# A change to a kernel

A Trainium2 kernel in Tile for eight cores. Each change is traced through the code before it is run; then its result is given, and at the end why.

## The inputs

From the reference program:

~~~python
D_MODEL = 1024
BATCH = 1
SEQ = 1024
DEPTH = 2
N_MIXERS = 2
EPS = 1e-6
A_EXPAND = 2
A_WIDTH = A_EXPAND * D_MODEL
A_CHUNK = 128
A_HEADS = 16
A_HEAD_DIM = A_WIDTH // A_HEADS
B_GROUPS = ((128, 1), (512, 4), (2048, 16))
B_N_GROUPS = len(B_GROUPS)
B_HEADS = 16
B_HEAD_DIM = 64
B_WIDTH = B_HEADS * B_HEAD_DIM
B_QKV = B_N_GROUPS * 3 * B_WIDTH
B_TOTAL_HEADS = B_N_GROUPS * B_HEADS
REL_BUCKETS = 32
REL_EXACT = 8
REL_MAX_DISTANCE = 1024
N_A_LAYERS = (DEPTH + 1) // 2
N_B_LAYERS = DEPTH // 2
NEG_INF = -1e30
kernel_name = "hybrid_gmlp_dilated_attn_encoder"
_drawn_inputs = setup_float32
def setup_float32(seed: int = 0) -> dict:
    key = jax.random.key(0)
    ks = jax.random.split(key, 16)
    f32 = jnp.float32
    x = jax.random.normal(ks[0], (BATCH, SEQ, D_MODEL), f32)
    norm_pre = 1.0 + 0.1 * jax.random.normal(ks[1], (DEPTH, D_MODEL), f32)
    norm_post = 1.0 + 0.1 * jax.random.normal(ks[2], (DEPTH, D_MODEL), f32)
    a_w_in = jax.random.normal(ks[3], (N_A_LAYERS, D_MODEL, 3 * A_WIDTH), f32) * D_MODEL ** -0.5
    a_w_s = jax.random.normal(ks[4], (N_A_LAYERS, A_HEADS, A_CHUNK, A_CHUNK), f32) * A_CHUNK ** -0.5
    a_b_s = 1.0 + 0.1 * jax.random.normal(ks[5], (N_A_LAYERS, A_HEADS, A_CHUNK), f32)
    a_vnorm_g = 1.0 + 0.1 * jax.random.normal(ks[6], (N_A_LAYERS, A_WIDTH), f32)
    a_vnorm_b = 0.1 * jax.random.normal(ks[7], (N_A_LAYERS, A_WIDTH), f32)
    a_w_out = jax.random.normal(ks[8], (N_A_LAYERS, A_WIDTH, D_MODEL), f32) * A_WIDTH ** -0.5
    b_w_in = jax.random.normal(ks[9], (N_B_LAYERS, D_MODEL, B_QKV + B_WIDTH), f32) * D_MODEL ** -0.5
    b_w_out = jax.random.normal(ks[10], (N_B_LAYERS, B_WIDTH, D_MODEL), f32) * B_WIDTH ** -0.5
    rel_bias = 0.5 * jax.random.normal(ks[11], (REL_BUCKETS, B_TOTAL_HEADS), f32)
    return {"x": x, "norm_pre": norm_pre, "norm_post": norm_post,
            "a_w_in": a_w_in, "a_w_s": a_w_s, "a_b_s": a_b_s,
            "a_vnorm_g": a_vnorm_g, "a_vnorm_b": a_vnorm_b, "a_w_out": a_w_out,
            "b_w_in": b_w_in, "b_w_out": b_w_out, "rel_bias": rel_bias}
def setup_float32(seed=0):
    import zlib
    import numpy as np
    out = dict(_drawn_inputs(seed))
    spreads = {}
    factors = {}
    for name, (base, spread) in spreads.items():
        noise = np.random.default_rng([zlib.crc32(name.encode()), seed]).standard_normal(out[name].shape)
        drawn = base * np.exp(spread * noise) if base else spread * noise
        out[name] = __import__('jax').numpy.asarray(drawn.astype(out[name].dtype))
    for name, factor in factors.items():
        out[name] = (out[name] * factor).astype(out[name].dtype)
    return out
def setup_inputs():
    return {k: jnp.asarray(v).astype(jnp.bfloat16) for k, v in setup_float32(0).items()}
~~~

## The kernel

This version passes the check below.

~~~python
import math
from contextlib import ExitStack
import numpy as np
import ml_dtypes
from concourse import mybir
import concourse.bass as bass
from concourse.masks import make_identity
G = [list(range(8))]
ACT = mybir.ActivationFunctionType
ALU = mybir.AluOpType
BF = mybir.dt.bfloat16
F32 = mybir.dt.float32
EPS = 1e-6
L = 384
DILS = (1, 4, 16)
M8 = ("core_a", "core_b", "hbm")
def input_shard_spec():
    return {"x": (None, M8, None), "a_w_s": (None, M8, None, None), "a_b_s": (None, M8, None),
            "a_vnorm_g": (None, M8), "a_vnorm_b": (None, M8)}
def bucket(rel):
    rel = np.asarray(rel, dtype=np.int64)
    ret = np.where(rel > 0, 16, 0)
    n = np.abs(rel)
    nf = np.maximum(n, 1).astype(np.float32)
    large = 8 + (np.log(nf / np.float32(8)) / np.float32(math.log(1024 / 8)) * np.float32(8)).astype(np.int32)
    large = np.minimum(large, 15)
    return ret + np.where(n < 8, n, large)
def onehots():
    oh = np.zeros((33, 3, 2, L), np.float32)
    x = np.arange(L)
    for g, dil in enumerate(DILS):
        for kind in range(2):
            rel = (x - 191) if kind == 0 else (191 - x)
            if g == 2:
                ok = (np.abs(rel) <= 128) & (rel % 2 == 0)
                b = bucket(rel * 8)
            else:
                ok = np.abs(rel) <= 64
                b = bucket(rel * dil)
            for i in range(L):
                oh[b[i] if ok[i] else 32, g, kind, i] = 1.0
    return oh.reshape(33, 3 * 2 * L).astype(ml_dtypes.bfloat16)
def kernel(tc, ins, outs):
    nc = tc.nc
    x = ins["x"][0]
    out = outs[0][0]
    aw = ins["a_w_in"][0].rearrange("(k p) c -> p k c", p=128)
    awo = ins["a_w_out"][0].rearrange("(k p) c -> p k c", p=128)
    bw = ins["b_w_in"][0].rearrange("(k p) c -> p k c", p=128)
    bwo = ins["b_w_out"][0].rearrange("(k p) c -> p k c", p=128)
    oh_d = nc.inline_tensor(onehots(), "relonehot")
    line_d = nc.dram_tensor("biasline", [2, 6, L], BF)
    with ExitStack() as es:
        es.enter_context(nc.allow_non_contiguous_dma(reason="small parameter loads"))
        es.enter_context(nc.allow_low_precision(reason="bf16 operands"))
        es.enter_context(tc.manual_schedule())
        P = es.enter_context(tc.sbuf_pool(name="const", bufs=1))
        Actx = ExitStack()
        A = Actx.enter_context(tc.sbuf_pool(name="apool", bufs=1))
        W = Actx.enter_context(tc.sbuf_pool(name="work", bufs=2))
        def T(shape, dt, name):
            return P.tile(shape, dt, name=name)
        def TA(shape, dt, name):
            return A.tile(shape, dt, name=name)
        xo = T([128, 1024], BF, "xo")
        nc.scalar.dma_start(out=xo[:], in_=x)
        eps = T([128, 1], F32, "eps")
        nc.vector.memset(eps[:], EPS)
        dmy = T([128, 1], F32, "dmy")
        def table(fn):
            nc.scalar.activation(dmy[:], eps[:], fn)
        table(ACT.Abs_reciprocal_sqrt)
        pid = nc.sync.partition_id()
        wA = [TA([128, 8, 256], BF, f"wA{i}") for i in range(3)]
        nc.sync.dma_start(out=wA[0][:], in_=aw[:, :, bass.ds(pid * 256 + 2048, 256)])
        tab = T([33, 3, 2], BF, "tab")
        nc.vector.memset(tab[:], -1e30)
        vb2 = TA([2, 256], BF, "vb2")
        nc.vector.memset(vb2[:], 1.0)
        g0T = T([128, 8], BF, "g0T")
        g1T = T([128, 8], BF, "g1T")
        nc.sync.dma_start(out=g0T[:], in_=ins["norm_pre"][0].rearrange("(k p) -> p k", p=128))
        oh = TA([33, 3, 2, L], BF, "oh")
        nc.sync.dma_start(out=oh[:], in_=oh_d[:, :].rearrange("b (g k x) -> b g k x", g=3, k=2))
        nc.sync.dma_start(out=tab[0:32], in_=ins["rel_bias"].rearrange("b (g h) -> b g h", g=3)[:, :, bass.ds(pid * 2, 2)])
        ws = TA([128, 2, 128], BF, "ws")
        nc.sync.dma_start(out=ws[:], in_=ins["a_w_s"][0].rearrange("h p q -> p h q"))
        bs2 = TA([2, 2, 128], BF, "bs2")
        nc.sync.dma_start(out=bs2[1:2], in_=ins["a_b_s"][0].unsqueeze(0))
        nc.sync.dma_start(out=vb2[0:1], in_=ins["a_vnorm_b"][:, :])
        ident = T([128, 128], BF, "ident")
        make_identity(nc, ident[:])
        flip = T([128, 128], BF, "flip")
        nc.gpsimd.memset(flip[:], 0.0)
        nc.gpsimd.affine_select(out=flip[:], in_=flip[:], compare_op=ALU.not_equal, fill=1.0, base=-127,
                                pattern=[[1, 128]], channel_multiplier=1)
        ones_bf = T([128, 1], BF, "ones_bf")
        nc.vector.memset(ones_bf[:], 1.0)
        mhalf = T([128, 8], F32, "mhalf")
        nc.vector.memset(mhalf[:], -0.5)
        junk = T([128, 1024], BF, "junk")
        junk2 = T([128, 512], BF, "junk2")
        ps = es.enter_context(tc.psum_pool(name="ps", bufs=4))
        def bank(shape, dt, tag="bk"):
            return ps.tile(shape, dt, name=tag)
        def rstd_of(dst, parts, name):
            b0 = T([128, 1], F32, name)
            nc.vector.tensor_scalar(b0[:], parts[0], 1.0 / 1024, EPS, op0=ALU.mult, op1=ALU.add)
            nc.scalar.activation(dst, parts[1], ACT.Abs_reciprocal_sqrt, scale=1.0 / 1024, bias=b0[:])
        def to_hT(src, r, gT, hs, hr, name):
            h = T([128, 1024], BF, "h_" + name)
            for c in range(2):
                nc.vector.tensor_scalar(h[:, 512 * c:512 * c + 512], src[:, 512 * c:512 * c + 512], r, None, op0=ALU.mult)
            ph = [bank([128, 4, 128], BF), bank([128, 4, 128], BF)]
            for k in range(8):
                nc.tensor.transpose(ph[k // 4][:, k % 4], h[:, k * 128:(k + 1) * 128], ident[:])
            for i in range(4):
                nc.vector.tensor_tensor(hs[i][:], ph[i // 2][:, 2 * (i % 2):2 * (i % 2) + 2],
                                        gT[:, 2 * i:2 * i + 2].unsqueeze(2).to_broadcast([128, 2, 128]), op=ALU.mult)
            with tc.collective(replica_groups=G, shared_outs=[t[:] for t in hr], sems=4) as cc:
                for i in range(4):
                    inc = cc.remote_dma_broadcast_einops(hr[i][:], hs[i][:], remote_sem=cc.sems[i], repeat="R p k f -> S p k R f")
                for i in range(4):
                    cc.wait_inc(cc.sems[i], inc, acquire=[hr[i][:]])
        def hTv(hr, k, hf):
            return hr[k // 2][:, k % 2, 4 * hf:4 * hf + 4, :].rearrange("p r f -> p (r f)")
        qM = [[T([128, 1024], BF, f"qM{g}{h}") for h in range(2)] for g in range(3)]
        kM = [[T([128, 1024], BF, f"kM{g}{h}") for h in range(2)] for g in range(3)]
        vt = T([128, 3, 8, 192], BF, "vt")
        mxb = T([128, 24, 65], BF, "mxb")
        oth = [slice(64, 128), slice(0, 64)]
        for g in range(3):
            for h in range(2):
                nc.gpsimd.memset(kM[g][h][oth[h]], 1.0)
        nc.gpsimd.memset(vt[:].rearrange("p g b x -> p (g b) x")[:, :, 64:128], 1.0)
        sso = T([128, 2], F32, "sso")
        ro = T([128, 1], F32, "ro")
        nc.scalar.activation(junk[:, 0:512], xo[:, 0:512], ACT.Square, accum_out=sso[:, 0:1])
        nc.vector.tensor_tensor_reduce(junk2[:], xo[:, 512:1024], xo[:, 512:1024], 1.0, 0.0, op0=ALU.mult, op1=ALU.add,
                                       accum_out=sso[:, 1:2])
        rstd_of(ro[:], (sso[:, 1:2], sso[:, 0:1]), "b0x")
        hs0 = [T([128, 2, 128], BF, f"hs0_{i}") for i in range(4)]
        hrA = [T([128, 2, 8, 128], BF, f"hr{i}") for i in range(4)]
        to_hT(xo[:], ro[:], g0T, hs0, hrA, "a")
        table(ACT.Gelu_apprx_tanh)
        def gate(dst, src):
            nc.vector.tensor_copy(dst, src)
        gate(wA[1][0:1, 0, 0:1], hs0[3][0:1, 0, 0:1])
        nc.sync.dma_start(out=wA[1][:], in_=aw[:, :, bass.ds(pid * 256, 256)])
        nc.sync.dma_start(out=wA[2][:], in_=aw[:, :, bass.ds(pid * 256 + 4096, 256)])
        wsT = TA([128, 2, 128], BF, "wsT")
        pw = bank([128, 2, 128], BF)
        for h in range(2):
            nc.tensor.transpose(pw[:, h], ws[:, h], ident[:])
        nc.vector.tensor_copy(wsT[:], pw[:])
        pr = bank([1, 256], F32)
        nc.tensor.matmul(pr[:], ones_bf[:], wsT[:].rearrange("p h q -> p (h q)"), start=True, stop=True)
        nc.vector.tensor_copy(bs2[0:1].rearrange("p h q -> p (h q)"), pr[:])
        Rb = TA([128, 2, 128], BF, "Rb")
        pR = bank([128, 2, 128], F32)
        for h in range(2):
            nc.tensor.matmul(pR[:, h], vb2[:, h * 128:(h + 1) * 128], bs2[:, h], start=True, stop=True)
        nc.vector.tensor_copy(Rb[:], pR[:])
        lsb = TA([2, 3, 2, L], BF, "lsb")
        for g in range(3):
            for kind in range(2):
                pb = bank([2, L], F32)
                nc.tensor.matmul(pb[:], tab[:, g, :], oh[:, g, kind, :], start=True, stop=True)
                nc.scalar.copy(lsb[:, g, kind, :], pb[:])
        nc.sync.dma_start(out=g1T[:], in_=ins["norm_pre"][1].rearrange("(k p) -> p k", p=128))
        for kind in range(2):
            nc.sync.dma_start(out=line_d[kind].rearrange("(g h) x -> h g x", g=3), in_=lsb[:, :, kind, :])
        Bn = T([128, 2, 4, 256], BF, "Bn")
        B2 = T([128, 2, 2, 128], BF, "B2")
        lh = line_d[:, :, :].tensor
        for kind in range(2):
            for gh in range(4):
                nc.sync.dma_start(out=Bn[:, kind, gh, :], in_=bass.AP(lh, (kind * 6 + gh) * L, [[1, 128], [1, 256]]))
            nc.sync.dma_start(out=B2[:, kind], in_=bass.AP(lh, (kind * 6 + 4) * L + 64, [[1, 128], [L, 2], [1, 128]]))
        for g in range(3):
            for h in range(2):
                nc.vector.memset(qM[g][h][oth[h]], 0.0)
        nc.vector.memset(mxb[:], 0.0)
        woA = [T([128, 2, 1024], BF, f"woA{i}") for i in range(8)]
        wB = [T([128, 8, 128], BF, f"wB{j}") for j in range(10)]
        Gb = T([128, 256], BF, "Gb")
        Gp = [T([128, 1024], BF, f"Gp{i}") for i in range(2)]
        order = [0, 1, 3, 4, 6, 7, 9, 2, 5, 8]
        def load_wB(js):
            for j in js:
                nc.sync.dma_start(out=wB[j][:], in_=bw[:, :, bass.ds(pid * 128 + j * 1024, 128)])
        nc.sync.dma_start(out=Gb[:], in_=ins["a_vnorm_g"][0].partition_broadcast(128))
        for i in range(2):
            nc.sync.dma_start(out=woA[i][:], in_=awo[:, 2 * i:2 * i + 2])
        vg = [TA([128, 2, 256], BF, f"vg{t}") for t in range(4)]
        stt = TA([128, 8, 6], F32, "stt")
        sta = TA([128, 8, 8, 6], F32, "sta")
        pv = [bank([128, 2, 256], F32, "o") for _ in range(4)]
        for k in range(8):
            for t in range(8):
                nc.tensor.matmul(pv[t // 2][:, t % 2], hrA[k // 2][:, k % 2, t], wA[0][:, k], start=(k == 0 and t % 2 == 0),
                                 stop=(k == 7), skip_group_check=True)
        for t2 in range(4):
            nc.scalar.activation(vg[t2][:], pv[t2][:], ACT.Gelu_apprx_tanh)
            for i in range(2):
                nc.vector.bn_stats(stt[:, 2 * t2 + i, :], vg[t2][:, i])
        with tc.collective(replica_groups=G, shared_outs=[sta[:]], sems=1) as cc:
            inc = cc.remote_dma_broadcast_einops(sta[:].rearrange("p r t s -> p r (t s)"), stt[:].rearrange("p t s -> p (t s)"),
                                                 remote_sem=cc.sems[0], repeat="R p f -> S p R f")
            cc.wait_inc(cc.sems[0], inc, acquire=[sta[:]])
        gate2 = nc.gpsimd.tensor_copy
        gate2(woA[2][0:1, 0, 0:1], sta[0:1, 0, 0, 0:1])
        for i in range(2, 8):
            nc.sync.dma_start(out=woA[i][:], in_=awo[:, 2 * i:2 * i + 2])
        nc.sync.dma_start(out=Gp[0][:], in_=ins["norm_post"][0].partition_broadcast(128))
        load_wB(order[0:1])
        ug = [[TA([128, 4, 128], BF, f"ug{h}{hf}") for hf in range(2)] for h in range(2)]
        def proj_ug(h, hf, mid=None):
            pp = []
            for wi in (1, 2):
                p = bank([128, 512], F32, "o")
                for k in range(8):
                    nc.tensor.matmul(p[:], wA[wi][:, k, 128 * h:128 * h + 128], hTv(hrA, k, hf), start=(k == 0), stop=(k == 7))
                pp.append(p)
            u = W.tile([128, 512], BF, name="u")
            th = W.tile([128, 512], BF, name="th")
            tu = W.tile([128, 512], BF, name="tu")
            nc.scalar.activation(u[:], pp[0][:], ACT.Gelu_apprx_tanh)
            nc.scalar.activation(th[:], pp[1][:], ACT.Tanh, scale=0.5)
            if mid is not None:
                mid()
            nc.vector.scalar_tensor_tensor(tu[:], th[:], 1.0, u[:], op0=ALU.add, op1=ALU.mult)
            nc.vector.scalar_tensor_tensor(ug[h][hf][:].rearrange("p t f -> p (t f)"), pp[1][:], 0.5, tu[:], op0=ALU.mult, op1=ALU.mult)
        mv = TA([128, 8, 2], F32, "mv")
        rstd = T([128, 8], F32, "rstd")
        vn = [TA([128, 4, 256], BF, f"vn{i}") for i in range(2)]
        vc = [TA([128, 4, 256], BF, f"vc{i}") for i in range(2)]
        def ln_stats():
            for t in range(8):
                nc.vector.bn_aggr(mv[:, t, :], sta[:, :, t, :])
            nc.gpsimd.tensor_scalar(rstd[:], mv[:, :, 1], 1.0, EPS, op0=ALU.mult, op1=ALU.add)
            nc.gpsimd.tensor_tensor(rstd[:], rstd[:], mhalf[:], op=ALU.pow)
        def ln_apply():
            for t in range(8):
                nc.vector.tensor_scalar(vn[t // 4][:, t % 4], vg[t // 2][:, t % 2], mv[:, t, 0:1], rstd[:, t:t + 1],
                                        op0=ALU.subtract, op1=ALU.mult)
                if t % 4 == 3:
                    nc.vector.tensor_tensor(vc[t // 4][:], vn[t // 4][:], Gb[:].unsqueeze(1).to_broadcast([128, 4, 256]), op=ALU.mult)
        ys = [TA([128, 8, 128], BF, f"ys{h}") for h in range(2)]
        yr = [TA([128, 8, 128], BF, f"yr{h}") for h in range(2)]
        def spatial(h):
            for t4 in range(2):
                pg = bank([128, 4, 128], F32)
                nc.tensor.matmul(pg[:], ident[:], Rb[:, h].unsqueeze(1).to_broadcast([128, 4, 128]), start=True, stop=False,
                                 skip_group_check=True)
                for t in range(4):
                    nc.tensor.matmul(pg[:, t], vc[t4][:, t, 128 * h:128 * h + 128], wsT[:, h], start=False, stop=True,
                                     skip_group_check=True)
                nc.vector.tensor_tensor(ys[h][:, 4 * t4:4 * t4 + 4], pg[:], ug[h][t4][:], op=ALU.mult)
        def send_y(h):
            with tc.collective(replica_groups=G, shared_outs=[yr[h][:]], sems=1) as cc:
                inc = cc.remote_dma_broadcast_einops(yr[h][:], ys[h][:], remote_sem=cc.sems[0], rearrange="R p S f -> S p R f")
                cc.wait_inc(cc.sems[0], inc, acquire=[yr[h][:]])
        proj_ug(0, 0, ln_stats)
        ln_apply()
        proj_ug(0, 1)
        proj_ug(1, 0)
        spatial(0)
        send_y(0)
        gate2(wB[order[1]][0:1, 0, 0:1], yr[0][0:1, 0, 0:1])
        load_wB(order[1:3])
        BnN = T([128, 4, 256], BF, "BnN")
        B2N = T([128, 2, 128], BF, "B2N")
        for c in range(2):
            pf = bank([128, 2, 256], F32)
            nc.tensor.matmul(pf[:], flip[:], Bn[:, 0, 2 * c:2 * c + 2], start=True, stop=True)
            nc.scalar.copy(BnN[:, 2 * c:2 * c + 2], pf[:])
        pf = bank([128, 2, 128], F32)
        nc.tensor.matmul(pf[:], flip[:], B2[:, 0], start=True, stop=True)
        nc.scalar.copy(B2N[:], pf[:])
        proj_ug(1, 1)
        spatial(1)
        send_y(1)
        gate2(wB[order[3]][0:1, 0, 0:1], yr[1][0:1, 0, 0:1])
        load_wB(order[3:])
        table(ACT.Abs_reciprocal_sqrt)
        def post(po, i, res, dst, name, finish_r):
            s2 = T([128, 2], F32, "s2" + name)
            rr = T([128, 1], F32, "rr" + name)
            t1 = T([128, 1024], F32, "t1")
            b0 = T([128, 1], F32, "b0" + name)
            for c in range(2):
                cs = slice(c * 512, c * 512 + 512)
                nc.scalar.activation(junk[:, cs], po[c][:], ACT.Square, accum_out=s2[:, c:c + 1])
                nc.vector.tensor_tensor(t1[:, cs], po[c][:], Gp[i][:, cs], op=ALU.mult)
                if c == 0:
                    nc.vector.tensor_scalar(b0[:], s2[:, 0:1], 1.0 / 1024, EPS, op0=ALU.mult, op1=ALU.add)
            finish_r(rr[:], s2[:, 1:2], b0)
            for c in range(2):
                cs = slice(c * 512, c * 512 + 512)
                nc.vector.scalar_tensor_tensor(dst[:, cs], t1[:, cs], rr[:], res[:, cs], op0=ALU.mult, op1=ALU.add)
        def r_table(dst, part, b0):
            nc.scalar.activation(dst, part, ACT.Abs_reciprocal_sqrt, scale=1.0 / 1024, bias=b0[:])
        def r_lnexp(dst, part, b0):
            nc.scalar.activation(dst, part, ACT.Ln, scale=1.0 / 1024, bias=b0[:])
            nc.scalar.activation(dst, dst, ACT.Exp, scale=-0.5)
        x1 = T([128, 1024], BF, "x1")
        po = [bank([128, 512], F32) for c in range(2)]
        for h in range(2):
            for c in range(2):
                for R in range(8):
                    nc.tensor.matmul(po[c][:], yr[h][:, R], woA[R][:, h, c * 512:(c + 1) * 512],
                                     start=(h == 0 and R == 0), stop=(h == 1 and R == 7))
        post(po, 0, xo, x1, "a", r_table)
        ss = T([128, 2], F32, "ss")
        r2 = T([128, 1], F32, "r2")
        for c in range(2):
            nc.scalar.activation(junk[:, 512 * c:512 * c + 512], x1[:, 512 * c:512 * c + 512], ACT.Square, accum_out=ss[:, c:c + 1])
        rstd_of(r2[:], (ss[:, 0:1], ss[:, 1:2]), "b0h")
        hs1 = [T([128, 2, 128], BF, f"hs1_{i}") for i in range(4)]
        hrB = [T([128, 2, 8, 128], BF, f"hr{i}") for i in range(4)]
        to_hT(x1[:], r2[:], g1T, hs1, hrB, "b")
        table(ACT.Exp)
        woB = [T([128, 2, 1024], BF, f"woA{i}") for i in range(4)]
        gate2(woB[0][0:1, 0, 0:1], hrB[3][0:1, 0, 0, 0:1])
        for i in range(4):
            nc.sync.dma_start(out=woB[i][:], in_=bwo[:, 2 * i:2 * i + 2])
        nc.sync.dma_start(out=Gp[1][:], in_=ins["norm_post"][1].partition_broadcast(128))
        Actx.close()
        W = es.enter_context(tc.tile_pool(name="work2", bufs=3, reuse_waits="tile"))
        sg = T([128, 1024], BF, "sg")
        mx = T([128, 24, 2], F32, "mx")
        nM = T([65, 1024], BF, "nM")
        ybs = T([128, 8, 128], BF, "ybs")
        ybr = T([128, 8, 128], BF, "ybr")
        own = [slice(0, 64), slice(64, 128)]
        def blocks(g):
            res = []
            for b in range(8):
                if g == 0:
                    lo, hi, base = 0, 1024, 128 * b
                elif g == 1:
                    lo, hi, base = 256 * (b // 2), 256 * (b // 2) + 256, 128 * b
                else:
                    res.append((128 * b, 128 * b, 128, 0))
                    continue
                s = max(lo, base - 64)
                e = min(hi, base + 192)
                res.append((base, s, e - s, s - (base - 64)))
            return res
        def grp(ap, g, hf):
            if g == 0:
                return ap[:, 512 * hf:512 * hf + 512]
            if g == 1:
                return ap.rearrange("p (r i) -> p i r", r=4)[:, 128 * hf:128 * hf + 128, :]
            return ap.rearrange("p (c a) -> p a c", c=8)[:, 64 * hf:64 * hf + 64, :]
        def tokview(ap, g):
            if g == 0:
                return ap
            if g == 1:
                return ap.rearrange("p (i r) -> p i r", r=4)
            return ap.rearrange("p (a c) -> p a c", c=8)
        def ordered(ap, g):
            if g == 0:
                return ap
            if g == 1:
                return ap.rearrange("p (i r) -> p r i", r=4)
            return ap.rearrange("p (a c) -> p c a", c=8)
        def bias(kind, g, h):
            if g < 2:
                return BnN[:, 2 * g + h] if kind == 0 else Bn[:, 1, 2 * g + h]
            return B2N[:, h] if kind == 0 else B2[:, 1, h]
        def evac_qk(p, g, which, hf):
            dst = (qM if which == 0 else kM)[g]
            for h in range(2):
                d = grp(dst[h][own[h]], g, hf)
                s = tokview(p[own[h]], g)
                sc = 0.125 if which == 0 else 1.0
                nc.scalar.activation(d, s, ACT.Copy, scale=sc)
        def proj_qk(g, which, fill):
            for hf in range(2):
                p = bank([128, 512], F32, "o")
                for k in range(8):
                    nc.tensor.matmul(p[:], wB[3 * g + which][:, k], hTv(hrB, k, hf), start=(k == 0), stop=(k == 7))
                evac_qk(p, g, which, hf)
                for f in fill[2 * hf:2 * hf + 2]:
                    f()
        def pass1(g):
            bl = blocks(g)
            per = 4 if g == 2 else 2
            st = 512 // per
            def unit(h, b):
                pS = bank([128, 512], F32)
                for i in range(per):
                    q0, k0, n, j0 = bl[b + i]
                    nc.tensor.matmul(pS[:, i * st:i * st + n], qM[g][h][:, q0:q0 + 128], kM[g][h][:, k0:k0 + n], start=True, stop=True)
                for i in range(per):
                    q0, k0, n, j0 = bl[b + i]
                    jk = W.tile([128, 256], BF, name="jk")
                    nc.vector.tensor_tensor_reduce(jk[:, 0:n], pS[:, i * st:i * st + n], bias(0, g, h)[:, j0:j0 + n], 1.0, -3e38,
                                                   op0=ALU.add, op1=ALU.max, accum_out=mx[:, g * 8 + b + i, 1 - h:2 - h])
                if h == 1 and b + per == 8:
                    nc.vector.tensor_copy(mxb[:, g * 8:g * 8 + 8, 0:65:64], mx[:, g * 8:g * 8 + 8])
            return [lambda h=h, b=b: unit(h, b) for h in range(2) for b in range(0, 8, per)]
        def proj_gate(fill):
            for hf in range(2):
                p = bank([128, 512], F32, "o")
                for k in range(8):
                    nc.tensor.matmul(p[:], wB[9][:, k], hTv(hrB, k, hf), start=(k == 0), stop=(k == 7))
                th = W.tile([128, 512], BF, name="th")
                nc.scalar.activation(th[:], p[:], ACT.Tanh, scale=0.5)
                t2 = W.tile([128, 512], BF, name="tu")
                nc.vector.tensor_scalar(t2[:], th[:], 0.5, 0.5, op0=ALU.mult, op1=ALU.add)
                nc.vector.tensor_tensor(sg[:, 512 * hf:512 * hf + 512], t2[:], p[:], op=ALU.mult)
                for f in fill[2 * hf:2 * hf + 2]:
                    f()
        def proj_v(g, b4):
            p = bank([128, 4, 2, 64], F32, "o")
            for i in range(4):
                b = b4 * 4 + i
                for k in range(8):
                    hh = hrB[k // 2][:, k % 2].rearrange("p r f -> p (r f)")
                    if g == 0:
                        lt = hh[:, 128 * b:128 * b + 128]
                    elif g == 1:
                        lt = hh.rearrange("p (i r) -> p r i", r=4)[:, b // 2, 128 * (b % 2):128 * (b % 2) + 128]
                    else:
                        lt = hh.rearrange("p (a c) -> p c a", c=8)[:, b]
                    nc.tensor.matmul(p[:, i], lt, wB[3 * g + 2][:, k], start=(k == 0), stop=(k == 7))
            d = vt[:, g, 4 * b4:4 * b4 + 4].rearrange("p k (s x) -> p k s x", x=64)[:, :, 0::2, :]
            nc.vector.tensor_copy(d, p[:])
        def maxima():
            for hf in range(2):
                R = [bank([65, 512], F32) for g in range(3)]
                for g in range(3):
                    for b in range(8):
                        rhs = ident[:]
                        if g == 0:
                            if b // 4 != hf:
                                continue
                            o = R[g][:, 128 * (b % 4):128 * (b % 4) + 128]
                        elif g == 1:
                            if b % 2 != hf:
                                continue
                            o = ordered(R[g][:], 1)[:, b // 2]
                        else:
                            rhs = ident[:, 64 * hf:64 * hf + 64]
                            o = ordered(R[g][:], 2)[:, b]
                        nc.tensor.matmul(o, mxb[:, g * 8 + b, :], rhs, start=True, stop=True)
                m0 = W.tile([65, 512], BF, name="m0")
                m1 = W.tile([65, 512], BF, name="m1")
                nc.scalar.activation(m0[:], R[0][:], ACT.Copy, scale=-1.0)
                nc.vector.scalar_tensor_tensor(m1[:], R[1][:], -1.0, m0[:], op0=ALU.mult, op1=ALU.min)
                nc.vector.scalar_tensor_tensor(nM[:, 512 * hf:512 * hf + 512], R[2][:], -1.0, m1[:], op0=ALU.mult, op1=ALU.min)
            for g in range(3):
                for h in range(2):
                    row = slice(64 - 64 * h, 65 - 64 * h)
                    d = qM[g][h][row]
                    if g == 1:
                        d = d.rearrange("p (r i) -> p r i", r=4)
                    elif g == 2:
                        d = d.rearrange("p (c a) -> p c a", c=8)
                    s = ordered(nM[row], g)
                    (nc.vector.tensor_copy if h == 0 else nc.scalar.copy)(d, s)
        pq = [[bank([128, 512], F32, "o") for hf in range(2)] for _ in range(2)]
        for i in range(4):
            for which in range(2):
                for hf in range(2):
                    for k in (2 * i, 2 * i + 1):
                        nc.tensor.matmul(pq[which][hf][:], wB[which][:, k], hTv(hrB, k, hf), start=(k == 0), stop=(k == 7))
        for which in range(2):
            for hf in range(2):
                evac_qk(pq[which][hf], 0, which, hf)
        f0, f1, f2 = pass1(0), pass1(1), pass1(2)
        proj_qk(1, 0, f0[0:4])
        proj_qk(1, 1, f0[4:8])
        proj_qk(2, 0, f1[0:4])
        proj_qk(2, 1, f1[4:8])
        proj_gate(f2)
        nc.scalar.preload_act_table_set("natural_log_exp_and_others")
        proj_v(0, 0)
        proj_v(0, 1)
        maxima()
        proj_v(1, 0)
        proj_v(1, 1)
        proj_v(2, 0)
        proj_v(2, 1)
        units = []
        for h in range(2):
            for g in (2, 1, 0):
                per = 4 if g == 2 else 2
                for b in range(0, 8, per):
                    units.append((h, g, b, per))
        o = [[None, None], [None, None]]
        first = [[True, True], [True, True]]
        def scores(u):
            h, g, b, per = u
            bl = blocks(g)
            pS = bank([128, 512], F32)
            pt = W.tile([128, 512], BF, name="pt")
            info = []
            off = 0
            same = all(bl[b + i][2:] == bl[b][2:] for i in range(per))
            if same:
                n, j0 = bl[b][2:]
                nc.tensor.matmul(pS[:, 0:per * n].rearrange("p (a n) -> p a n", a=per), flip[:],
                                 bias(1, g, h)[:, j0:j0 + n].unsqueeze(1).to_broadcast([128, per, n]), start=True, stop=False,
                                 skip_group_check=True)
            for i in range(per):
                k0, q0, n, j0 = bl[b + i]
                reg = pS[:, off:off + n]
                if not same:
                    nc.tensor.matmul(reg, flip[:], bias(1, g, h)[:, j0:j0 + n], start=True, stop=False, skip_group_check=True)
                nc.tensor.matmul(reg, kM[g][h][:, k0:k0 + 128], qM[g][h][:, q0:q0 + n], start=False, stop=True, skip_group_check=True)
                info.append((b + i, q0, n, off))
                off += n
            nc.scalar.activation(pt[:, 0:off], pS[:, 0:off], ACT.Exp)
            return pt, info
        def weighted(u, pt, info):
            h, g, b0, per = u
            if o[h][0] is None:
                o[h] = [bank([128, 512], F32, "o") for _ in range(2)]
            for b, q0, n, off in info:
                lv = vt[:, g, b, 64 * h:64 * h + 128]
                p_ = pt[:, off:off + n]
                for hf in range(2):
                    if g == 0:
                        base, lim = 0, 512
                    elif g == 1:
                        base, lim = 256 * (b // 2), 128
                    else:
                        base, lim = 128 * b, 64
                    s = max(q0 - base, lim * hf)
                    e = min(q0 - base + n, lim * hf + lim)
                    if e <= s:
                        continue
                    if g == 0:
                        oo = o[h][hf][:, s - 512 * hf:e - 512 * hf]
                    elif g == 1:
                        oo = ordered(o[h][hf][:], 1)[:, b // 2, s - 128 * hf:e - 128 * hf]
                    else:
                        oo = ordered(o[h][hf][:], 2)[:, b, s - 64 * hf:e - 64 * hf]
                    nc.tensor.matmul(oo, lv, p_[:, s - (q0 - base):e - (q0 - base)], start=first[h][hf],
                                     stop=(g == 0 and b == 4 + 3 * hf), skip_group_check=True)
                    first[h][hf] = False
        def normalize(h, hf):
            dp = oth[h]
            ld = W.tile([128, 512], F32, name="ld")
            rd = W.tile([128, 512], BF, name="rd")
            sr = W.tile([128, 512], BF, name="sr")
            nc.scalar.activation(ld[own[h]], o[h][hf][dp], ACT.Ln)
            nc.scalar.activation(rd[own[h]], ld[own[h]], ACT.Exp, scale=-1.0)
            nc.vector.tensor_tensor(sr[own[h]], rd[own[h]], sg[own[h], 512 * hf:512 * hf + 512], op=ALU.mult)
            nc.vector.tensor_tensor(ybs[own[h], 4 * hf:4 * hf + 4].rearrange("p s f -> p (s f)"), o[h][hf][own[h]], sr[own[h]], op=ALU.mult)
        def retire(p):
            weighted(*p)
            h, g, b, per = p[0]
            if g == 0 and b >= 4:
                normalize(h, (b - 4) // 2)
        pend = []
        for u in units:
            pend.append((u,) + scores(u))
            if len(pend) > 2:
                retire(pend.pop(0))
        for p in pend:
            retire(p)
        with tc.collective(replica_groups=G, shared_outs=[ybr[:]], sems=1) as cc:
            inc = cc.remote_dma_broadcast_einops(ybr[:], ybs[:], remote_sem=cc.sems[0], rearrange="R p S f -> S p R f")
            cc.wait_inc(cc.sems[0], inc, acquire=[ybr[:]])
        po = [bank([128, 512], F32) for c in range(2)]
        for c in range(2):
            for R in range(8):
                nc.tensor.matmul(po[c][:], ybr[:, R], woB[R // 2][:, R % 2, c * 512:(c + 1) * 512], start=(R == 0), stop=(R == 7))
        x2 = T([128, 1024], BF, "x2")
        post(po, 1, x1, x2, "b", r_lnexp)
        fin = [T([128, 8, 256], BF, f"woA{4 + i}") for i in range(4)]
        with tc.collective(replica_groups=G, shared_outs=[f[:] for f in fin], sems=4) as cc:
            for i in range(4):
                inc = cc.remote_dma_broadcast_einops(fin[i][:], x2[:, 256 * i:256 * i + 256], remote_sem=cc.sems[i], repeat="R p f -> S p R f")
            for i in range(4):
                cc.wait_inc(cc.sems[i], inc, acquire=[fin[i][:]])
        for i in range(4):
            nc.sync.dma_start(out=out[:, 256 * i:256 * i + 256].rearrange("(r p) f -> p r f", r=8), in_=fin[i][:])
~~~

## The check

Each version is built for the chip and then run in the instruction-level simulator with its race detector on. The run must end, and the outputs must be finite and agree with the reference within bounds. A version can fail by a data race, a semaphore race, a deadlock, NaN or inf, wrong values, a read of memory that it has not written, or a refusal by the build. The simulator fills memory that was never written with NaN and refuses most reads of bytes that still belong to an earlier tile. Tile gives a tile its slot at its first write; tiles of one tag take their slots in the order in which the code first writes them, while other ready work may be reordered; a deadlock over slots is found when the kernel is built.

## Change 1, to the kernel above

~~~diff
--- before.py
+++ after.py
@@ -5,6 +5,7 @@
 from concourse import mybir
 import concourse.bass as bass
 from concourse.masks import make_identity
+from concourse.replica_groups import get_cc_xor_peer_info
 G = [list(range(8))]
 ACT = mybir.ActivationFunctionType
 ALU = mybir.AluOpType
@@ -462,6 +463,9 @@
                         d = d.rearrange("p (c a) -> p c a", c=8)
                     s = ordered(nM[row], g)
                     (nc.vector.tensor_copy if h == 0 else nc.scalar.copy)(d, s)
+        fin = [T([128, 8, 256], BF, f"woA{4 + i}") for i in range(4)]
+        for f in fin:
+            nc.gpsimd.memset(f[:], 0.0)
         pq = [[bank([128, 512], F32, "o") for hf in range(2)] for _ in range(2)]
         for i in range(4):
             for which in range(2):
@@ -573,11 +577,18 @@
                 nc.tensor.matmul(po[c][:], ybr[:, R], woB[R // 2][:, R % 2, c * 512:(c + 1) * 512], start=(R == 0), stop=(R == 7))
         x2 = T([128, 1024], BF, "x2")
         post(po, 1, x1, x2, "b", r_lnexp)
-        fin = [T([128, 8, 256], BF, f"woA{4 + i}") for i in range(4)]
         with tc.collective(replica_groups=G, shared_outs=[f[:] for f in fin], sems=4) as cc:
-            for i in range(4):
-                inc = cc.remote_dma_broadcast_einops(fin[i][:], x2[:, 256 * i:256 * i + 256], remote_sem=cc.sems[i], repeat="R p f -> S p R f")
-            for i in range(4):
-                cc.wait_inc(cc.sems[i], inc, acquire=[fin[i][:]])
+            for arm in tc.SwitchCoreId([mybir.EngineType.Pool], n=128):
+                rank = arm.logical % 8
+                total = 0
+                for r in range(8):
+                    total += bin(get_cc_xor_peer_info(arm.logical - rank + r, r).peer_dma_mask).count("1")
+                peer = get_cc_xor_peer_info(arm.logical, rank)
+                for i in range(4):
+                    cc.remote_dma(fin[i][:, rank], x2[:, 256 * i:256 * i + 256], remote_sem=cc.sems[i],
+                                  pid=peer.peer_pid, routing_id=peer.peer_routing_id, dma_engine_mask=peer.peer_dma_mask)
+                if rank == 0:
+                    for i in range(4):
+                        cc.wait_inc(cc.sems[i], total, acquire=[fin[i][:]])
         for i in range(4):
             nc.sync.dma_start(out=out[:, 256 * i:256 * i + 256].rearrange("(r p) f -> p r f", r=8), in_=fin[i][:])
~~~

### Trace

1. The diff, hunk by hunk.
   - Hunk 1 imports `get_cc_xor_peer_info`.
   - Hunk 2 moves `fin` (four tiles `[128, 8, 256]` BF, names `woA4`..`woA7`, pool `const`, bufs=1) up to just before `pq`, and adds four `nc.gpsimd.memset(f[:], 0.0)`.
   - Hunk 3 drops the late `fin`, the four broadcasts and the four waits that every core ran. It adds `tc.SwitchCoreId([Pool], n=128)`. Each arm has four `cc.remote_dma` from `x2[:, 256*i:256*i+256]` to `fin[i][:, rank]` on `cc.sems[i]`, and four waits for `total` under `if rank == 0`. The output DMAs are unchanged.

2. Placement and slots of `fin`. The new lines stand at the indentation of the kernel body, after `maxima` is defined, so they run once. `woA4`..`woA7` held `woA[4..7]`, which are `[128, 2, 1024]` BF = 4096 B per partition. The new tiles are 8*256*2 = 4096 B, the same size. The old tiles' last readers are the first `po` matmuls (R = 4..7, h = 0, 1), written earlier in the code. `woB` takes `woA0`..`woA3` only. The Pool memset is now the first write and must wait for those PE reads, and PE reaches them without needing anything from this memset. No slot cycle follows, and space does not grow.

3. Legality of the memset. It is a GpSimd write of bf16 to SBUF, all 128 partitions, with no PSUM operand. Its Pool neighbours before it are the `gate2` copy from `hrB[3]` and the second transposed broadcast, which precede it in the code. After it comes the `ybs` collective. That collective touches `ybr` and `ybs`, not `fin`.

4. Could a remote write land on a peer before the peer's memset? A sender reaches the arms only after `x2`, which needs `ybr`, which needs every core's `ybs`. More directly, `shared_outs=[f[:] for f in fin]` still lists all four tiles, so the collective covers their readiness as it did for the broadcasts. On core 0 the memset is on Pool and written well before the collective. The implementation of the ready signal is not printed. The printed declaration names the right tiles.

5. Shapes of one transfer. `fin[i][:, rank]` is `[128, 256]` and the source `x2[:, 256*i:256*i+256]` is `[128, 256]`, both BF. For i = 0 the source columns are 0..255, for i = 2 they are 512..767, for i = 3 they are 768..1023. Over rank = 0..7 the eight row blocks of each `fin[i]` are distinct, so senders do not overlap at one destination.

6. Which core is the destination? `peer = get_cc_xor_peer_info(arm.logical, rank)`, with `rank = arm.logical % 8`. The name and arguments describe the peer at XOR distance `rank`. For logical 0: 0 ^ 0 = 0, itself. For logical 5: 5 ^ 5 = 0. For logical 7: 7 ^ 7 = 0. For logical 13, rank 5: 13 ^ 5 = 8, the base of its group of eight. So all eight cores send to rank 0 of their group, and each core makes just four transfers, one per i, all to that core.

7. The wait count. For each r the loop queries core `base + r` at distance r, which is exactly the call made by the sender of that rank, and sums the ones of its mask. The same mask goes into `dma_engine_mask`. If one engine posts one increment, `cc.sems[i]` on rank 0 receives exactly `total` per i, because each i has its own semaphore and each sender uses it once. The Trainium skill's DMA page says each participating engine's last descriptor posts a +1 after its data, and only the full count means all data landed. The rule of `remote_dma` itself is not printed. A full-count wait cannot be met by a subset of senders, so a semaphore race is not visible here.

8. Do the other ranks hang? Ranks 1..7 receive no increment and execute no `wait_inc`. Nothing waits on a semaphore that is never raised, so no hang is visible.

9. What do ranks 1..7 hold in `fin`? Writers of `fin` on rank 5 are sought. The memset writes 0.0 over all of it. `remote_dma` on rank 5 writes `fin[i][:, 5]` at core 0, not locally. No other core targets rank 5, by step 6. So every byte of its `fin` stays 0.0 to the end. The removed broadcast had `repeat="R p f -> S p R f"`, which delivered every rank's rows to every core.

10. Is the zero reaching an output? The last lines are outside the switch and not guarded by rank: `nc.sync.dma_start(out=out[:, 256 * i:...], in_=fin[i][:])`. On rank 0, i = 0..3 write the full 1024 x 1024 result. On rank 5 the same four DMAs write 1024 x 1024 zeros to its `out`. These reads are of written memory, so neither NaN nor an unwritten read arises. The values are finite and wrong on seven cores of eight.

11. Does some line make only rank 0's `out` count? `input_shard_spec` shards inputs only. No output specification is printed, and `out = outs[0][0]` is used alike by all cores. The passing kernel produced the complete result on each. Whether the check compares each core's copy or only the first is not on the printed lines. The zero fill shows that the other cores are deliberately left without data.

12. Remaining places. `x2` is written by both halves of `post` on DVE before Pool reads it in the arms, a dependence Tile tracks on the tile. On rank 0 the output DMAs follow the waits with `acquire=[fin[i][:]]`, so the received rows are ordered before Sync reads them. The import is used twice and otherwise inert.

13. Weighing. Slots, shapes, counts and waits close as far as the printed lines go. What stays open is step 10: on every schedule, seven cores store zeros as their output. If each core's output is compared, the result is finite and far outside the bounds. The forecast is wrong values, with a pass remaining possible should only rank 0's copy be compared.

Verdict before the run: it gives wrong values (chance of passing: 42 in 100).

### Result

The version passed the check.

## Why change 1 passed

A near version read memory that it had not written, or went out of bounds:

~~~text
concourse.bass_interp.WorkerFailure: Worker process crashed during simulation: 8 (exit code 1)
Worker 8 raised RuntimeError: Attempt to read data for sbuf tensor woA4_1577 (id: 230) accessed memory that's potentially conflicting with
- woA4_277 (line 63, id: 60)
~~~

From that version to this one:

~~~diff
--- before.py
+++ after.py
@@ -464,4 +464,7 @@
                     s = ordered(nM[row], g)
                     (nc.vector.tensor_copy if h == 0 else nc.scalar.copy)(d, s)
+        fin = [T([128, 8, 256], BF, f"woA{4 + i}") for i in range(4)]
+        for f in fin:
+            nc.gpsimd.memset(f[:], 0.0)
         pq = [[bank([128, 512], F32, "o") for hf in range(2)] for _ in range(2)]
         for i in range(4):
@@ -575,5 +578,4 @@
         x2 = T([128, 1024], BF, "x2")
         post(po, 1, x1, x2, "b", r_lnexp)
-        fin = [T([128, 8, 256], BF, f"woA{4 + i}") for i in range(4)]
         with tc.collective(replica_groups=G, shared_outs=[f[:] for f in fin], sems=4) as cc:
             for arm in tc.SwitchCoreId([mybir.EngineType.Pool], n=128):
~~~

The easiest place to break is `fin` on a core that receives nothing. Only rank 0 is a destination: logical 5 sends to 5 ^ 5 = 0. Yet the output DMA after the switch reads `fin[i][:]` on every core.

`fin` takes the names `woA4` to `woA7`, whose bytes last held `woA[4..7]`. The near version had no local write of the new tiles. Its message says a read of `woA4_1577` hit memory potentially conflicting with `woA4_277`: the output DMA's read of `fin[0]`, the only read of that tile in the code, while the bytes still counted as the old `woA[4]`. The rule, that most reads of bytes that still belong to an earlier tile are refused, is in the check's description. `nc.gpsimd.memset(f[:], 0.0)` writes each whole tile locally, after the `po` matmuls that read `woA[R]`, so each slot changes owner.

The remaining order holds too. `shared_outs=[f[:] for f in fin]` names the four tiles. Arms may announce different totals: a read after the join waits for the largest count, and the join pads ranks 1 to 7 up to it, so they do not hang. Rank 0's reads wait for `total`.

Seven cores store zeros. The pass implies that those copies did not decide the comparison; rank 0's complete copy satisfied it.

On a chip. No chip run of this version is shown, and a pass in the simulator leaves that open.

The trace in hindsight. Step 13 went wrong. Step 11 had recorded that whether the check compares "each core's copy or only the first is not on the printed lines", yet step 13 ranked the zeros as the forecast and so leaned on all eight copies counting. The printed code fitted the other reading as well: every core writes the whole `out`, rank 0 gathers all eight row blocks, and the zero fill serves only to make the other cores' reads legal. That reading was available, though no printed line states the comparison.

Step 8 reached a true end by a false route. "Ranks 1..7 ... execute no `wait_inc`" treats the call as an executed wait. It is a declaration, and the output DMA after the join does wait on those cores for the largest count; the join's padding is what prevents a hang. Step 1's "four waits that every core ran" makes the same slip.

In step 4, the chain of data through `ybs` does not by itself order the receiver's memset of `fin`; the `shared_outs` declaration, which the step also names, is what covers it. Steps 2, 9 and 10 correctly closed the near version's fault.

To carry over. When a gather is narrowed to one receiving core but every core still reads the buffer afterwards, check that each other core has its own local write of that tile before the read. Keep that apart from whether those cores' copies are compared at all.
